# A change to a kernel

A Trainium2 kernel in raw Bass. Each change is traced through the code before it is run; then its result is given, and at the end why.

## The inputs

From the reference program:

~~~python
D_MODEL = 2048
BATCH = 1
SEQ = 256
DEPTH = 2
DIFF_HEADS = 6
DIFF_HD = 64
DIFF_VD = 2 * DIFF_HD
GLA_HEADS = 4
GLA_DK = 64
GLA_DV = 128
GLA_GATE_RANK = 16
GLA_TAU = 16.0
GLA_CHUNK = 64
MLA_HEADS = 6
MLA_Q_RANK = 512
MLA_KV_RANK = 256
MLA_NOPE = 128
MLA_ROPE = 64
MLA_VD = 128
ROPE_THETA = 10000.0
D_FF = 5632
Q_BLOCK = 128
EPS = 1e-6
IN_SPLIT_SIZES = (
    DIFF_HEADS * 2 * DIFF_HD,
    DIFF_HEADS * 2 * DIFF_HD,
    DIFF_HEADS * DIFF_VD,
    GLA_HEADS * GLA_DK,
    GLA_HEADS * GLA_DK,
    GLA_HEADS * GLA_DV,
    GLA_GATE_RANK,
    GLA_HEADS * GLA_DV,
    MLA_Q_RANK,
    MLA_KV_RANK,
    MLA_ROPE,
)
IN_COLS = sum(IN_SPLIT_SIZES)
MIX_WIDTH = DIFF_HEADS * DIFF_VD + GLA_HEADS * GLA_DV + MLA_HEADS * MLA_VD
kernel_name = "hybrid_diffattn_gla_mla_parallel_heads"
_drawn_inputs = setup_inputs
def setup_inputs(seed: int = 0) -> dict:
    key = jax.random.key(seed)
    ks = jax.random.split(key, 24)
    f32 = jnp.float32
    def w(k, shape, fan_in):
        return jax.random.normal(k, shape, f32) * (fan_in ** -0.5)
    def gain(k, shape):
        return 1.0 + 0.02 * jax.random.normal(k, shape, f32)
    return {
        "x": jax.random.normal(ks[0], (BATCH, SEQ, D_MODEL), f32),
        "positions": jnp.broadcast_to(jnp.arange(SEQ, dtype=jnp.int32), (BATCH, SEQ)),
        "attn_norm": gain(ks[1], (DEPTH, D_MODEL)),
        "w_in": w(ks[2], (DEPTH, D_MODEL, IN_COLS), D_MODEL),
        "diff_lambda_q1": 0.1 * jax.random.normal(ks[3], (DEPTH, DIFF_HD), f32),
        "diff_lambda_k1": 0.1 * jax.random.normal(ks[4], (DEPTH, DIFF_HD), f32),
        "diff_lambda_q2": 0.1 * jax.random.normal(ks[5], (DEPTH, DIFF_HD), f32),
        "diff_lambda_k2": 0.1 * jax.random.normal(ks[6], (DEPTH, DIFF_HD), f32),
        "diff_subln": gain(ks[7], (DEPTH, DIFF_VD)),
        "gla_gate_w": w(ks[8], (DEPTH, GLA_GATE_RANK, GLA_HEADS * GLA_DK), GLA_GATE_RANK),
        "gla_gate_b": 0.01 * jax.random.normal(ks[9], (DEPTH, GLA_HEADS * GLA_DK), f32),
        "gla_norm": gain(ks[10], (DEPTH, GLA_DV)),
        "mla_q_norm": gain(ks[11], (DEPTH, MLA_Q_RANK)),
        "mla_w_q_b": w(ks[12], (DEPTH, MLA_Q_RANK, MLA_HEADS * (MLA_NOPE + MLA_ROPE)), MLA_Q_RANK),
        "mla_kv_norm": gain(ks[13], (DEPTH, MLA_KV_RANK)),
        "mla_w_kv_b": w(ks[14], (DEPTH, MLA_KV_RANK, MLA_HEADS * (MLA_NOPE + MLA_VD)), MLA_KV_RANK),
        "w_out": w(ks[15], (DEPTH, MIX_WIDTH, D_MODEL), MIX_WIDTH),
        "ffn_norm": gain(ks[16], (DEPTH, D_MODEL)),
        "w_gate": w(ks[17], (DEPTH, D_MODEL, D_FF), D_MODEL),
        "w_up": w(ks[18], (DEPTH, D_MODEL, D_FF), D_MODEL),
        "w_down": w(ks[19], (DEPTH, D_FF, D_MODEL), D_FF),
        "final_norm": gain(ks[20], (D_MODEL,)),
    }
def setup_inputs(seed=0):
    import zlib
    import numpy as np
    out = dict(_drawn_inputs(seed))
    spreads = {}
    factors = {'diff_subln': 4.107,
     'gla_gate_b': 8.0,
     'gla_norm': 6.468,
     'mla_q_norm': 8.0,
     'mla_kv_norm': 8.0,
     'ffn_norm': 2.921,
     'final_norm': 2.873}
    for name, (base, spread) in spreads.items():
        noise = np.random.default_rng([zlib.crc32(name.encode()), seed]).standard_normal(out[name].shape)
        drawn = base * np.exp(spread * noise) if base else spread * noise
        out[name] = __import__('jax').numpy.asarray(drawn.astype(out[name].dtype))
    for name, factor in factors.items():
        out[name] = (out[name] * factor).astype(out[name].dtype)
    return out
~~~

## The kernel

This version passes the check below. Parts that the changes do not touch are left out, as marked.

~~~python
from contextlib import ExitStack
import numpy as np
import concourse.bass as bass
from concourse import mybir
F32 = mybir.dt.float32
F32R = mybir.dt.float32r
U8 = mybir.dt.uint8
I32 = mybir.dt.int32
ALU = mybir.AluOpType
ACT = mybir.ActivationFunctionType
AX = mybir.AxisListType
P = 128
D_MODEL, SEQ, DEPTH = 2048, 256, 2
# ... lines 14 to 16 left out
ROPE_THETA, D_FF, EPS = 10000.0, 5632, 1e-6
NT = SEQ // P
KT = D_MODEL // P
FT = D_FF // P
NCH = 512
FF_CHUNKS = D_FF // NCH
LEAD = 3
# ... lines 24 to 36 left out
LATE = [(part + g * G3, G3) for g in range(2) for part in (0, DIFF_QK)] + [(2 * DIFF_QK + g * G3, G3) for g in range(2)]
# ... lines 38 to 43 left out
U_FF = U_OUT + 4 * (D_MODEL // NCH)
BODY = 8 + D_MODEL // NCH
U_SECOND = U_FF + 8
U_BODY = U_SECOND + BODY
FIRST_SET = 1
LOOP_FROM = 2
U_PEEL = U_BODY + BODY * (FF_CHUNKS - 1 - LOOP_FROM)
# ... lines 51 to 57 stand in the diff
R_OUT = R_LATE + len(LATE) // 2
R_FF = R_OUT + 2
OUT_KT = [[6, 7, 8, 9], [10, 11, 12, 13], [14, 15, 0, 1], [2, 3, 4, 5]]
LEVELS = [64, 32, 16, 8, 4, 2, 1, 0]
N_LEVELS = 1 + len(LEVELS)
# ... lines 63 to 71 left out
def last_unit(c):
    if c < len(EARLY):
        return max(n for n, (chunk, _) in enumerate(EARLY_UNITS) if chunk == c)
# ... lines 75 to 138 left out
def bank_rounds():
    used = {b: 0 for b in (4, 5, 6, 7)}
    of = {}
    def take(layer, key, banks):
        of[layer, key] = {}
        for b in banks:
            of[layer, key][b] = used[b]
            used[b] += 1
    for layer in range(DEPTH):
# ... lines 148 to 184 left out
SET_CHUNKS = FF_CHUNKS - FIRST_SET
SETS = (0, 3, 4, 6)
PAIRS = (1, 2, 5, 7)
K_SET = len(SETS)
SECOND_SETS, SECOND_PAIRS = (3, 4, 6), (0, 1, 2, 5, 7)
SECOND_TILES = (8, 9), (10, 11), (12, 13), (3, 7), (14, 15)
N_SETS = len(SECOND_SETS) + K_SET * (FF_CHUNKS - LOOP_FROM)
DOWN_BANKS = (4, 6), (5, 7), (0, 1), (2, 3)
TURN_BANKS = 4, 6
# ... lines 194 to 198 left out
def program(nc, x, positions, w_in, w_q_b, w_kv_b, w_out, w_gate, w_up, w_down, gate_w, gains, rows,
            final_norm, consts, levels, causal, out):
    with ExitStack() as ctx:
        def sem(name):
            return ctx.enter_context(nc.semaphore(name))
# ... lines 204 to 212 left out
        def arena(name, shape, dt, word):
            return place(name, shape, dt, arena_at + 4 * word)
# ... lines 215 to 238 left out
        cross = arena("cross", [P, 2, 2, P], F32, A_CROSS)
        gate_z = arena("gate_z", [P, 2, SEQ], F32, A_ATT)
        gate_e = arena("gate_e", [P, 2, SEQ], F32, A_ATT + 2 * SEQ)
        lam_prod = arena("lam_prod", [P, 2 * DIFF_HD], F32, A_CROSS)
        ones = arena("ones", [P, SEQ], F32, A_CROSS)
# ... lines 244 to 251 stand in the diff
        kept = [arena(f"kept{i}", [P, NCH], F32, 32 * SEQ + NCH * i) for i in range(5)]
        sums = [arena(f"sums{i}", [P, 3, NCH], F32, 42 * SEQ + 3 * NCH * i) for i in range(3)]
        sums_lo = [arena(f"sums_lo{i}", [P, 3, NCH], F32R, 42 * SEQ + 3 * NCH * i) for i in range(3)]
        sums_hi = [arena(f"sums_hi{i}", [P, 3, NCH], F32R, 60 * SEQ + 3 * NCH * i) for i in range(3)]
        x_whole = arena("x_whole", [P, 2 * K_SET, SEQ], F32, 60 * SEQ)
# ... lines 257 to 273 left out
        resid = sb("resid", [P, NT, D_MODEL], F32)
# ... lines 275 to 295 left out
        bank = [ctx.enter_context(nc.psum_tensor(f"bank{i}", [P, NCH], F32)) for i in range(8)]
        full = [sem(f"full{s}") for s in range(4)]
        first_in = [sem(f"first_in{k}") for k in range(len(PIECES))]
        warm_made = sem("warm_made")
        first_hi, first_lo = sem("first_hi"), sem("first_lo")
        full_x, hi_made_x, lo_made_x = sem("full_x"), sem("hi_made_x"), sem("lo_made_x")
        hi_made = [sem(f"hi_made{s}") for s in range(4)]
        lo_made = [sem(f"lo_made{s}") for s in range(4)]
        used = [sem(f"used{s}") for s in range(4)]
        acc_out_act = [sem(f"acc_out_act{p}") for p in range(2)]
        acc_out_vec = [sem(f"acc_out_vec{p}") for p in range(2)]
        bank_full = {b: sem(f"bank_full{b}") for b in (4, 5, 6, 7)}
        bank_free = {b: sem(f"bank_free{b}") for b in (4, 5, 6, 7)}
        setup_in, rows_in, halves_made = sem("setup_in"), sem("rows_in"), sem("halves_made")
        consts_in, masks_in, masks_made = sem("consts_in"), sem("masks_in"), sem("masks_made")
        x_in = [sem(f"x_in{c}") for c in range(4)]
# ... lines 312 to 317 stand in the diff
        m_squared, qa_scaled = sem("m_squared"), sem("qa_scaled")
        qa_hi_made = sem("qa_hi_made")
        roped, krt_cleared = sem("roped"), sem("krt_cleared")
        gate_neg, gate_ln, gate_silu = sem("gate_neg"), sem("gate_ln"), sem("gate_silu")
        span_made, decay_made, level_made = sem("span_made"), sem("decay_made"), sem("level_made")
        gla_mixed, diff_mixed = sem("gla_mixed"), sem("diff_mixed")
        masked, exped, probs_made = sem("masked"), sem("exped"), sem("probs_made")
        sums_inverted = sem("sums_inverted")
        lam_dot, lam_exp = sem("lam_dot"), sem("lam_exp")
        silu_made, act_made = sem("silu_made"), sem("act_made")
        turned, ft_hi_made, ft_lo_made = sem("turned"), sem("ft_hi_made"), sem("ft_lo_made")
        xs_raw, xs_hi_made, xs_made = sem("xs_raw"), sem("xs_hi_made"), sem("xs_made")
        sum_chain, sums_made, raw_hi_made = sem("sum_chain"), sem("sums_made"), sem("raw_hi_made")
        first_kept, combined, combine_chain = sem("first_kept"), sem("combined"), sem("combine_chain")
        gate_made, up_made = sem("gate_made"), sem("up_made")
        positions_made, angles, waves = sem("positions_made"), sem("angles"), sem("waves")
        act_chain, vec_chain = sem("act_chain"), sem("vec_chain")
        stored = sem("stored")
# ... lines 336 to 353 left out
        def in_set(n):
            return U_SECOND <= n < U_LAST and (n - U_SECOND) % BODY in sets_of(n)
        def sums_of(n):
            return sets_of(n).index((n - U_SECOND) % BODY) % 3
        def set_index(n):
            q = sets_of(n).index((n - U_SECOND) % BODY)
# ... lines 360 to 372 left out
        def _(sp):
            def load_x(c):
                part = slice(c * NCH, (c + 1) * NCH)
                sp.dma_start(resid[:, :, part], x[:, part].rearrange("(t p) d -> p t d", p=P)).then_inc(x_in[c], 16)
# ... lines 377 to 384 left out
            def load(quad, n, sources, second_first=False):
# ... lines 386 to 388 left out
                sp.wait_ge(used[s], quad + 1)
# ... lines 390 to 395 left out
            def halves_of(w, layer, kts, col, cols):
                kts = list(kts)
                cut = (len(kts) + 1) // 2
                return [w[layer, part[0] * P:(part[-1] + 1) * P, bass.ds(col, cols)] for part in (kts[:cut], kts[cut:])]
            for layer in range(DEPTH):
                def quad(n):
                    return layer * QUADS + n // 4
# ... lines 403 to 425 left out
                for pair in range(2):
                    for i in range(8):
                        n = U_OUT + 8 * pair + i
                        load(quad(n), n, [part for kts in (OUT_KT[i // 2][:2], OUT_KT[i // 2][2:])
                                          for part in [w_out[layer, kts[0] * P:(kts[1] + 1) * P,
                                                             bass.ds((2 * pair + i % 2) * NCH, NCH)]]])
                def load_gate_up(n0, turn, f):
# ... lines 433 to 441 left out
                def load_sets(n0, turn, f):
                    for i in range(8):
                        n = n0 + i
                        s = n % 4
                        sp.wait_ge(used[s], quad(n) + turn + 1)
# ... lines 447 to 473 left out
            sp.wait_ge(act_made, DEPTH * FF_CHUNKS * NT)
# ... lines 475 to 483 left out
        def _(pe):
# ... lines 485 to 488 left out
            for layer in range(DEPTH):
                def need(s, per_layer, k):
                    pe.wait_ge(s, layer * per_layer + k)
# ... lines 492 to 502 left out
                def unit(n, kts, parity, operand, first, last, turn=0, norm=None, midway=()):
# ... lines 504 to 506 left out
                    if not opening:
                        pe.wait_ge(lo_made[s], made(layer * QUADS + n // 4, n) + turn)
# ... lines 509 to 540 left out
                    mm.then_inc(used[s], 1)
# ... lines 542 to 553 left out
                def norm_turn(which, rounds, at=None):
                    at = layer if at is None else at
                    for r in rounds:
                        if at == 0 and which == "norm1":
                            pe.wait_ge(x_in[r // 2], 16)
                        else:
                            pe.wait_ge(x_added, at * X_ADDS + NT * (r // 2 + 1) + (ADDS if which == "norm2" else 0))
# ... lines 561 to 577 left out
                def mla_unit(h, kv):
# ... lines 579 to 583 left out
                    pe.wait_ge(lo_made[s], made(layer * QUADS + n // 4, n))
# ... lines 585 to 604 left out
                    mm.then_inc(used[s], 1)
# ... lines 606 to 669 left out
                def diff_turn(i):
                    g, part = i // 2, i % 2
                    projected_by_now(7 + i)
                    for b, heads in ((6, (0, 1)), (7, (2,))):
                        ps = bank_taken(("diff_turn", i), b)
                        for k, h in enumerate(heads):
                            for t in range(NT):
                                col = part * DIFF_QK + (3 * g + h) * P
# ... lines 678 to 784 left out
                def ff_turn(f, banks):
                    pe.wait_ge(act_made, layer * (FF_CHUNKS * NT) + NT * f + NT)
                    for half, b in enumerate(banks):
                        for i in range(2):
                            for t in range(NT):
                                j = 2 * half + i
                                mm = transpose(bank[b][:, i * SEQ + t * P:i * SEQ + (t + 1) * P],
                                               act_sb[:, t, j * P:(j + 1) * P])
                        mm.then_inc(turned, 1)
# ... lines 794 to 800 stand in the diff
                            acc_taken(half, R_FF)
                        else:
                            pe.wait_ge((silu_made, act_made)[half], layer * (FF_CHUNKS * NT) + NT * f)
                        for u in range(4):
                            unit(n0 + 4 * half + u, range(4 * u, 4 * u + 4), half, normed, u == 0, u == 3,
                                 norm="norm2" if n0 == U_FF and half == 0 else None)
                            if n0 == U_FF and half == 0 and u == 0:
                                norm_turn("norm2", range(KT // 4, KT // 2))
                            if half == 0 and u == 1 and n0 != U_FF:
                                ff_turn(f - 1, TURN_BANKS)
# ... lines 811 to 818 left out
                def set_unit(n, q, f, turn, first, last, own=False):
                    s = n % 4
                    pe.wait_ge(lo_made[s], made(layer * QUADS + n // 4, n) + turn)
# ... lines 822 to 826 left out
                    if first:
                        pe.wait_ge(act_made, layer * (FF_CHUNKS * NT) + NT * f)
                        added(f - 2, 4)
                    product(7, mixed_x[0], summed[1], first or own, last)
                    product(5, mixed_x[2], summed[0], first or own, last)
                    if first:
                        added(f - 2, 6)
                    product(0, token(0, q), raw[0], first, False)
                    product(1, mixed_x[3], raw[2], first, False)
                    if first:
                        added(f - 2, 8)
# ... lines 838 to 841 left out
                    product(6, mixed_x[1], raw[3], first or own, last).then_inc(used[s], 1)
                def pair_unit(n, kts, turn, start, stop, by_token=False):
                    s = n % 4
                    pe.wait_ge(lo_made[s], made(layer * QUADS + n // 4, n) + turn)
                    order = [(i, t) for t in range(NT) for i in range(2)] if by_token else \
                            [(i, t) for i in range(2) for t in range(NT)]
                    for i, t in order:
                        if by_token and (i, t) == (0, 1):
                            pe.wait_ge(act_made, layer * (FF_CHUNKS * NT) + NT)
                        for part in range(2):
                            mm = product(2 * t + part, token(t, kts[i]),
                                         (blocks(w_hi[s])[:, 2 * part + i, :], blocks(w_lo[s])[:, 2 * part + i, :]),
                                         i == 0 and start[2 * t + part], stop and i == 1)
                    mm.then_inc(used[s], 1)
                def gate_up_sets(f, n0, turn=0):
                    for i in range(8):
                        if i in SETS:
                            set_unit(n0 + i, SETS.index(i), f, turn, SETS.index(i) == 0, SETS.index(i) == K_SET - 1)
                        else:
                            m = PAIRS.index(i)
                            pair_unit(n0 + i, (2 * K_SET + 2 * m, 2 * K_SET + 2 * m + 1), turn,
                                      [False] * 3 + [m == 0], m == len(PAIRS) - 1)
                def gate_up_second():
                    n0 = U_SECOND
                    for i in range(8):
                        if i == 0:
                            pe.wait_ge(silu_made, layer * (FF_CHUNKS * NT) + NT)
# ... lines 869 to 874 left out
                        if i == 1:
                            ff_turn(0, TURN_BANKS)
                def down(f, c, n0, turn=0, after_set=True):
# ... lines 878 to 885 left out
                    elif c == 2:
                        if after_set:
                            pe.wait_ge(up_made, layer * SET_CHUNKS + f + 2 - FIRST_SET)
                        else:
                            pe.wait_ge(act_made, layer * (FF_CHUNKS * NT) + NT * (f + 2))
                    n = n0 + c
                    s = n % 4
                    pe.wait_ge(lo_made[s], made(layer * QUADS + n // 4, n) + turn)
                    for k in range(4):
                        for t in range(NT):
                            mm = product(DOWN_BANKS[c][t], tuple(x[0][:, k, t * P:(t + 1) * P] for x in (f_hi, f_lo)),
                                         (blocks(w_hi[s])[:, k, :], blocks(w_lo[s])[:, k, :]), k == 0, k == 3)
                    mm.then_inc(used[s], 1)
                def last_down(f):
                    hidden_in(f)
                    last = layer == DEPTH - 1
                    for t, c in LAST_ORDER[last]:
# ... lines 903 to 908 left out
                        else:
                            pe.wait_ge(lo_made[s], made(layer * QUADS + n // 4, n))
                        b, adds = LAST_BANK[last][t, c]
                        added(f - 1, adds)
                        for k in range(4):
                            mm = product(b, tuple(x[1][:, k, t * P:(t + 1) * P] for x in (f_hi, f_lo)),
# ... lines 915 to 921 stand in the diff
                for c in range(4):
                    down(0, c, U_SECOND + 8)
                added(0, 2)
                ff_turn(1, TURN_BANKS)
                with pe.Fori(LOOP_FROM, FF_CHUNKS - 1) as f:
# ... lines 927 to 929 left out
                    added(f - 1, 2)
                    ff_turn(f, TURN_BANKS)
                gate_up_sets(FF_CHUNKS - 1, U_PEEL)
                for c in range(4):
                    down(FF_CHUNKS - 2, c, U_PEEL + 8)
                    if c == 2:
                        added(FF_CHUNKS - 2, 2)
                        ff_turn(FF_CHUNKS - 1, TURN_BANKS)
                last_down(FF_CHUNKS - 1)
        @block.scalar
        def _(act):
# ... lines 941 to 948 left out
            act.activation(warm[:, :], halves[:, 0:1], ACT.Copy)
            def round_unit(quad, n):
# ... lines 951 to 953 left out
                act.activation(w_hi[s][:, 0:kts * cols], stage[s][:, 0:kts * cols], ACT.Copy).then_inc(hi_made[s], 1)
            def round_first(i):
                n, k, m = PIECES[i]
                part = slice(k * NCH, (k + m) * NCH)
                act.wait_ge(first_in[i], 16)
                act.activation(w_hi[n][:, part], stage[n][:, part], ACT.Copy).then_inc(first_hi, 1)
            for layer in range(DEPTH):
                count[0] = 0
                def need(s, per_layer, k):
                    act.wait_ge(s, layer * per_layer + k)
# ... lines 964 to 966 left out
                def complete(n):
                    need(used[n % 4], QUADS, n // 4 + 2)
                def gain(i):
                    return gain_sb[:, layer, i:i + 1]
                def square(t, c, added, nth):
                    need(x_added, X_ADDS, added)
                    need(squared, 2 * ADDS, nth)
                    act.activation(junk[:, :], resid[:, t, c * NCH:(c + 1) * NCH], ACT.Square,
# ... lines 975 to 978 left out
                def norm_hi(which, rounds, at):
                    g0 = G_ATTN if which == "norm1" else G_FFN
                    for r in rounds:
                        b = norm_bank(at, which, r)
                        act.wait_ge(bank_full[b], ROUND[at, (which, r)][b] + 1)
                        for i in range(2):
                            kt = 2 * r + i
                            act.activation(xt_hi[:, kt, :], bank[b][:, i * SEQ:(i + 1) * SEQ], ACT.Copy,
                                           scale=gain_sb[:, at, g0 + kt:g0 + kt + 1]).then_inc(xt_hi_made, 1)
                def opening():
# ... lines 989 to 995 left out
                    for c in range(4):
# ... lines 997 to 1003 left out
                        for t in range(NT):
# ... lines 1005 to 1007 left out
                            act.activation(junk[:, :], resid[:, t, c * NCH:(c + 1) * NCH], ACT.Square,
# ... lines 1009 to 1013 left out
                def norm2():
                    for r in range(KT // 2):
                        if r in (KT // 4, KT // 4 + 2):
                            n = U_FF + (r - KT // 4) // 2 + 1
                            round_unit(layer * QUADS + n // 4, n)
                        norm_hi("norm2", [r], layer)
                    squares_of(3, ADDS)
                def evac(c):
# ... lines 1022 to 1025 left out
                    act.activation(projected(0, col, cols), bank[2 * (c % 2)][:, 0:cols], ACT.Copy, scale=rstd_x[:, 0:1])\
# ... lines 1027 to 1052 left out
                def gla_turn(_):
                    ps = bank_in(("gla_turn", 0), 6)
                    act.activation(grt[:, :], ps[0:GLA_RANK, 0:SEQ], ACT.Copy).then_inc(bank_free[6], 1)
# ... lines 1056 to 1073 left out
                def rope_turn(_):
                    ps = bank_in(("rope_turn", 0), 4)
                    act.activation(qrt[:, 0:2, :].rearrange("p a b -> p (a b)"), ps[:, :], ACT.Copy)\
# ... lines 1077 to 1079 left out
                    act.activation(krt[0:64, 0, :], ps[0:64, SEQ:2 * SEQ], ACT.Copy)
                    act.activation(krt[64:128, 1, :], ps[64:128, SEQ:2 * SEQ], ACT.Copy)
                    act.activation(qrt[:, 2, :], ps[:, 0:SEQ], ACT.Copy).then_inc(bank_free[5], 1)
                def diff_turn(i):
                    dst = dkt if i % 2 else dqt
                    ps = bank_in(("diff_turn", i), 6)
                    act.activation(dst[:, 0:2, :].rearrange("p a b -> p (a b)"), ps[:, :], ACT.Copy)\
                       .then_inc(bank_free[6], 1)
                def head_exp(j):
# ... lines 1089 to 1093 left out
                    for branch in range(1 if j < MLA_HEADS else 2):
                        for t in range(NT):
                            k = 4 * (j % 2) + 2 * branch + t
                            part = e_of(j)[branch][:, t * P:t * P + (t + 1) * P]
                            last = act.activation(part, part, ACT.Exp, bias=nmx[:, k:k + 1], scale=scale,
                                                  accum_out=esum[:, k:k + 1])
                    last.then_inc(exped, 1)
                def head_turn(j):
                    ps = bank_in(("head_turn", j), 4)
                    act.activation(pt[PT_OF[j]][:, :], ps[:, 0:3 * P], ACT.Copy).then_inc(bank_free[4], 1)
                def mix_turn(kt0):
                    ps = bank_in(("mix_turn", kt0), mix_bank(kt0))
                    hi, _, at = mixed(kt0)
                    act.activation(hi[:, at:at + 2, :].rearrange("p a b -> p (a b)"), ps[:, :], ACT.Copy)\
# ... lines 1108 to 1115 left out
                for n in range(U_FF):
# ... lines 1117 to 1123 left out
                    if (1 if layer == 0 else 0) <= n < U_FF - LEAD + 1:
                        round_unit(layer * QUADS + (n + LEAD) // 4, n + LEAD)
                    if n >= U_OUT and (n - U_OUT) % 8 >= 6 and n < U_FF - 1:
                        squares_of(2 * ((n - U_OUT) // 8) + (n - U_OUT) % 2, ADDS)
                norm2()
                def ff_turn(f, banks, to):
                    for half, b in enumerate(banks):
                        act.wait_ge(turned, layer * (2 * FF_CHUNKS) + 2 * f + half + 1)
                        dst = f_hi[to][:, 2 * half:2 * half + 2, :].rearrange("p a b -> p (a b)")
                        act.activation(dst, bank[b][:, :], ACT.Copy).then_inc(ft_hi_made, 1)
                def prepare(n, turn=0, sets=0, between=None):
                    quad = layer * QUADS + n // 4 + turn
                    if not in_set(n):
                        round_unit(quad, n)
                        if between:
                            between()
                        return
                    s = n % 4
                    act.wait_ge(full[s], made(quad, n) * 32)
                    act.activation(w_hi[s][:, 0:3 * NCH], stage[s][:, 0:3 * NCH], ACT.Copy).then_inc(raw_hi_made, 1)
                    if between:
                        between()
                    act.wait_ge(sums_made, layer * N_SETS + set_index(n) + 1 + sets)
                    act.activation(w_hi[s][:, 3 * NCH:], stage[s][:, 3 * NCH:], ACT.Copy)
                    act.activation(sums_hi[sums_of(n)][:, :, :], sums[sums_of(n)][:, :, :], ACT.Copy).then_inc(hi_made[s], 1)
                def gate_up(f, n0):
                    for i in range(8):
                        prepare(n0 + i + LEAD)
                        if i == 1 and n0 != U_FF:
                            ff_turn(f - 1, TURN_BANKS, 0)
                        if i == 3:
                            if n0 == U_FF:
                                need(rstd_made, len(POW), POW["norm2"] + 1)
                            act.wait_ge(used[3], layer * QUADS + (n0 + 3) // 4 + 2)
# ... lines 1158 to 1160 left out
                        if i == 5 and n0 == U_FF:
                            act.wait_ge(xs_raw, layer + 1)
                            act.activation(xs_hi[:, :, :, :], xs[:, :, :, :], ACT.Copy).then_inc(xs_hi_made, 1)
                def gate_up_sets(f, n0, turn=0, sets=0):
                    for i in range(8):
                        if i == SETS[-1] + 1:
                            act.wait_ge(used[SETS[-1] % 4], layer * QUADS + (n0 + SETS[-1]) // 4 + 2 + turn)
                            act.activation(kept[0][:, :], bank[4][:, :], ACT.Copy).then_inc(first_kept, 1)
                        prepare(n0 + i + LEAD, turn, sets)
                        if n0 == U_SECOND and i == 1:
                            ff_turn(0, TURN_BANKS, 0)
                def silus(f):
                    for t in range(NT):
# ... lines 1174 to 1185 stand in the diff
                with act.Fori(LOOP_FROM, FF_CHUNKS - 1) as f:
                    gate_up_sets(f, U_BODY, 3 * f - 3 * LOOP_FROM, K_SET * f - K_SET * LOOP_FROM)
                    down(f - 1, U_BODY + 8, 3 * f - 3 * LOOP_FROM, K_SET * f - K_SET * LOOP_FROM)
                gate_up_sets(FF_CHUNKS - 1, U_PEEL)
# ... lines 1190 to 1201 stand in the diff
                        round_unit(layer * QUADS + n // 4, n)
                        if c >= 2:
                            norm_hi("norm1", range(2 * c - 4, 2 * c - 2), layer + 1)
                        if c < 3:
                            for t in range(NT):
                                square(t, c, X_ADDS + NT * c + t + 1, 2 * ADDS + NT * c + t)
                    continue
                for t in range(NT):
                    for c in range(4):
                        square(t, c, X_ADDS + 4 * t + c + 1, 2 * ADDS + 4 * t + c)
                    act.wait_ge(rstd_made, DEPTH * len(POW) + t + 1)
                    for i in range(2):
                        act.wait_ge(gain_taken, 2 * t + i + 1)
                        cols = slice((2 + i) * NCH, (3 + i) * NCH)
                        act.activation(xn[:, t, cols], xn[:, t, cols], ACT.Copy, scale=rstd_x[:, t:t + 1])\
# ... lines 1217 to 1219 left out
        def _(pool):
# ... lines 1221 to 1224 left out
            for layer in range(DEPTH):
                def need(s, per_layer, k):
                    pool.wait_ge(s, layer * per_layer + k)
# ... lines 1228 to 1231 left out
                for n in range(U_FF):
                    for name, arg in HOOKS.get(n, []):
# ... lines 1234 to 1236 left out
                            power("gla", 8)
                        if name == "rope_turn":
                            need(span_made, N_LEVELS - 1, N_LEVELS - 1)
                            pool.memset(krt[64:128, 0, :], 0.0)
                            pool.memset(krt[0:64, 1, :], 0.0).then_inc(krt_cleared, 1)
# ... lines 1242 to 1247 stand in the diff
        @block.vector
        def _(vec):
            count = [0]
            def rest_of_unit(quad, n):
                s = n % 4
# ... lines 1253 to 1257 left out
            for i, free in enumerate([*used, *bank_free.values()]):
                vec.memset(mx[:, i:i + 1], 0.0).then_inc(free, 1)
            def rest_of_first(i):
                n, k, m = PIECES[i]
                part = slice(k * NCH, (k + m) * NCH)
                vec.wait_ge(first_hi, i + 1)
                vec.tensor_tensor(w_lo[n][:, part], stage[n][:, part], w_hi[n][:, part].bitcast(F32), ALU.subtract)\
                   .then_inc(first_lo, 1)
            for layer in range(DEPTH):
                count[0] = 0
                def need(s, per_layer, k):
                    vec.wait_ge(s, layer * per_layer + k)
# ... lines 1270 to 1280 left out
                def complete(n):
                    need(used[n % 4], QUADS, n // 4 + 2)
# ... lines 1283 to 1286 left out
                def scaled(n, width, of):
                    vec.tensor_scalar(ms[:, 0:n], of, 1.0 / width, EPS, ALU.mult, ALU.add).then_inc(ms_made, 1)
# ... lines 1289 to 1300 left out
                def mean_square(seen):
                    need(squared, 2 * ADDS, ADDS * seen + ADDS)
                    link(vec.tensor_reduce(ms[:, 0:NT], ssq[:, :, :], AX.X, ALU.add))
                    scaled(NT, D_MODEL, ms[:, 0:NT])
                def opening():
# ... lines 1306 to 1311 left out
                    for c in range(4):
# ... lines 1313 to 1320 left out
                        vec.memset(esum[:, c:c + 1], 1.0).then_inc(x_added, NT)
# ... lines 1322 to 1325 left out
                def norm2():
                    for r in range(KT // 2):
                        if r in (KT // 4, KT // 4 + 2):
                            n = U_FF + (r - KT // 4) // 2 + 1
                            rest_of_unit(layer * QUADS + n // 4, n)
# ... lines 1331 to 1340 left out
                def angles_made(_):
                    inv = k_sb[:, K_INV:K_INV + 32]
                    for t in range(NT):
                        ang, turns = sin_sb[:, t, 0, :], cos_sb[:, t, 0, :]
                        link(vec.tensor_scalar(ang, inv, pos_f[:, t:t + 1], None, ALU.mult))
                        link(vec.tensor_scalar(turns, ang, 1.0 / (2 * np.pi), ROUNDER, ALU.mult, ALU.add))
                        link(vec.tensor_scalar(turns, turns, ROUNDER, None, ALU.subtract))
                        for part in TWO_PI:
                            link(vec.scalar_tensor_tensor(ang, turns, -part, ang, ALU.mult, ALU.add))
                        link(vec.tensor_scalar(ang, ang, 3.1415925, -3.1415925, ALU.min, ALU.max))
                        link(vec.scalar_tensor_tensor(turns, ang, -1.0, ang, ALU.mult, ALU.min))
                        vec.tensor_scalar(turns, turns, float(np.pi / 2), None, ALU.add).then_inc(angles, 1)
                def qa_rms(_):
                    need(m_squared, 4, 4)
                    vec.tensor_scalar(ms[:, 0:2], m_ss[:, 0:2], 1.0 / MLA_Q_RANK, EPS, ALU.mult, ALU.add)
                    vec.tensor_scalar(ms[:, 2:4], m_ss[:, 2:4], 1.0 / MLA_KV_RANK, EPS, ALU.mult, ALU.add)\
# ... lines 1357 to 1572 left out
                def add_to_resid(c, parity, n):
                    complete(n)
                    for t in range(NT):
                        part = resid[:, t, c * NCH:(c + 1) * NCH]
                        vec.tensor_tensor(part, bank[2 * parity + t][:, :], part, ALU.add)\
                           .then_inc(x_added, 1)
                if layer == 0:
                    opening()
                for n in range(U_FF):
# ... lines 1582 to 1591 left out
                    if (1 if layer == 0 else 0) <= n < U_FF - LEAD + 1:
                        rest_of_unit(layer * QUADS + (n + LEAD) // 4, n + LEAD)
                norm2()
                def ff_turn(f, banks, to):
                    for half, b in enumerate(banks):
                        vec.wait_ge(turned, layer * (2 * FF_CHUNKS) + 2 * f + half + 1)
                        vec.wait_ge(ft_hi_made, layer * (2 * FF_CHUNKS) + 2 * f + half + 1)
                        at = slice(2 * half, 2 * half + 2)
                        vec.tensor_tensor(f_lo[to][:, at, :].rearrange("p a b -> p (a b)"), bank[b][:, :],
                                          f_hi[to][:, at, :].rearrange("p a b -> p (a b)").bitcast(F32), ALU.subtract)\
                           .then_inc(ft_lo_made, 1)
                def prepare(n, turn=0, sets=0, between=None):
                    quad = layer * QUADS + n // 4 + turn
                    if not in_set(n):
                        if between:
                            between()
                        rest_of_unit(quad, n)
                        return
                    s = n % 4
                    k = layer * N_SETS + set_index(n) + sets
                    w, x = stage[s][:, :].rearrange("p (b n) -> p b n", b=4), sums[sums_of(n)]
                    vec.wait_ge(full[s], made(quad, n) * 32)
                    vec.tensor_tensor(x[:, 0:2, :], w[:, 1:3, :], w[:, 3:4, :].to_broadcast([P, 2, NCH]), ALU.add)\
                       .then_inc(sum_chain, 1)
                    vec.wait_ge(sum_chain, 2 * k + 1)
                    vec.tensor_tensor(w[:, 3, :], x[:, 0, :], w[:, 2, :], ALU.add).then_inc(sum_chain, 1)
                    vec.wait_ge(sum_chain, 2 * k + 2)
                    vec.tensor_tensor(x[:, 2, :], w[:, 3, :], w[:, 0, :], ALU.add).then_inc(sums_made, 1)
                    if between:
                        between()
                    vec.wait_ge(sums_made, k + 1)
                    vec.wait_ge(raw_hi_made, k + 1)
                    vec.tensor_tensor(w_lo[s][:, 0:3 * NCH], stage[s][:, 0:3 * NCH], w_hi[s][:, 0:3 * NCH].bitcast(F32),
                                      ALU.subtract)
                    vec.wait_ge(hi_made[s], made(quad, n))
                    vec.tensor_tensor(w_lo[s][:, 3 * NCH:], stage[s][:, 3 * NCH:], w_hi[s][:, 3 * NCH:].bitcast(F32),
                                      ALU.subtract)
                    vec.tensor_tensor(sums_lo[sums_of(n)][:, :, :], x[:, :, :], sums_hi[sums_of(n)][:, :, :].bitcast(F32),
                                      ALU.subtract).then_inc(lo_made[s], 1)
                def mixed_tokens():
                    link(vec.tensor_tensor(x_whole[:, :, :], xt_hi[:, 0:2 * K_SET, :].bitcast(F32),
                                           xt_lo[:, 0:2 * K_SET, :].bitcast(F32), ALU.add))
                    part = {(t, h): x_whole[:, K_SET * h:K_SET * (h + 1), t * P:(t + 1) * P]
                            for t in range(NT) for h in range(2)}
                    link(vec.tensor_tensor(xs[:, 0, :, :], part[1, 1], part[0, 1], ALU.subtract))
                    link(vec.tensor_tensor(xs[:, 1, :, :], part[1, 0], xs[:, 0, :, :], ALU.subtract))
                    vec.tensor_tensor(xs[:, 2, :, :], part[1, 1], part[1, 0], ALU.subtract)
                    vec.tensor_tensor(xs[:, 3, :, :], part[0, 0], xs[:, 1, :, :], ALU.subtract).then_inc(xs_raw, 1)
                def gate_up(f, n0):
                    for i in range(8):
                        if i < 7:
                            prepare(n0 + i + LEAD)
# ... lines 1644 to 1650 left out
                        if i == 7:
                            need(rstd_made, len(POW), POW["norm2"] + 1)
                            vec.wait_ge(used[3], layer * QUADS + (n0 + 7) // 4 + 2)
                            for t in range(NT):
                                vec.wait_ge(silu_made, layer * (FF_CHUNKS * NT) + f * NT + t + 1)
# ... lines 1656 to 1658 left out
                            prepare(n0 + i + LEAD)
                def combine(f, n0, turn):
                    k = layer * SET_CHUNKS + f - FIRST_SET
                    vec.wait_ge(used[SETS[-1] % 4], layer * QUADS + (n0 + SETS[-1]) // 4 + 2 + turn)
# ... lines 1663 to 1666 left out
                    vec.tensor_tensor(gate1[:, :], bank[7][:, :], both[:, :], ALU.add).then_inc(combine_chain, 1)
                    vec.tensor_tensor(up0[:, :], bank[5][:, :], both[:, :], ALU.add)
                    vec.wait_ge(combine_chain, k + 1)
                    vec.tensor_tensor(up1[:, :], bank[5][:, :], gate1[:, :], ALU.add).then_inc(combined, 1)
                def activate(f, n0, turn):
                    k = layer * SET_CHUNKS + f - FIRST_SET
                    vec.wait_ge(used[3], layer * QUADS + (n0 + 7) // 4 + 2 + turn)
                    vec.wait_ge(combined, 2 * k + 2)
                    vec.tensor_tensor(kept[0][:, :], bank[0][:, :], kept[0][:, :], ALU.add).then_inc(gate_made, 1)
                    vec.tensor_tensor(kept[2][:, :], bank[2][:, :], kept[2][:, :], ALU.subtract).then_inc(gate_made, 1)
                    vec.tensor_tensor(kept[3][:, :], bank[1][:, :], kept[3][:, :], ALU.add)
                    vec.tensor_tensor(kept[4][:, :], bank[3][:, :], kept[4][:, :], ALU.add).then_inc(up_made, 1)
                    vec.wait_ge(up_made, k + 1)
                    for t in range(NT):
                        vec.wait_ge(silu_made, layer * (FF_CHUNKS * NT) + f * NT + t + 1)
                        vec.scalar_tensor_tensor(act_sb[:, t, :], kept[3 + t][:, :], rstd_x[:, t:t + 1], act_sb[:, t, :],
                                                 ALU.mult, ALU.mult).then_inc(act_made, 1)
                def gate_up_sets(f, n0, turn=0, sets=0):
                    for i in range(8):
                        if i == SETS[-1] + 1:
                            combine(f, n0, turn)
# ... lines 1688 to 1709 stand in the diff
                        need(down_made, 4, c + 1)
                    else:
                        complete(n)
                    part = resid[:, t, c * NCH:(c + 1) * NCH]
                    vec.tensor_tensor(part, bank[LAST_BANK[layer == DEPTH - 1][t, c][0]][:, :], part, ALU.add)\
                       .then_inc(x_added, 1)
                def last_down():
                    for c in range(4):
# ... lines 1718 to 1721 left out
                        n = U_LAST + c + LEAD
                        rest_of_unit(layer * QUADS + n // 4, n)
                def gained(t, c):
                    cols = slice(c * NCH, (c + 1) * NCH)
                    vec.wait_ge(x_added, DEPTH * X_ADDS + 4 * t + c + 1)
                    vec.tensor_tensor(xn[:, t, cols], resid[:, t, cols], last_gain[:, cols], ALU.mult).then_inc(gain_taken, 1)
                def finish(t):
                    vec.wait_ge(squared, 2 * ADDS * DEPTH + 4 * t + 4)
                    vec.tensor_reduce(ms[:, t:t + 1], ssq[:, t, :], AX.X, ALU.add).then_inc(vec_chain, 1)
                    vec.wait_ge(vec_chain, DEPTH * VEC_LINKS + t + 1)
                    vec.tensor_scalar(ms[:, t:t + 1], ms[:, t:t + 1], 1.0 / D_MODEL, EPS, ALU.mult, ALU.add)\
                       .then_inc(ms_made, 1)
                    vec.wait_ge(rstd_made, DEPTH * len(POW) + t + 1)
                    for c in range(2):
                        cols = slice(c * NCH, (c + 1) * NCH)
                        vec.scalar_tensor_tensor(xn[:, t, cols], resid[:, t, cols], rstd_x[:, t:t + 1], last_gain[:, cols],
# ... lines 1738 to 1747 left out
                gate_up_sets(1, U_SECOND)
                down(0, U_SECOND + 8)
                with vec.Fori(LOOP_FROM, FF_CHUNKS - 1) as f:
                    gate_up_sets(f, U_BODY, 3 * f - 3 * LOOP_FROM, K_SET * f - K_SET * LOOP_FROM)
                    down(f - 1, U_BODY + 8, 3 * f - 3 * LOOP_FROM, K_SET * f - K_SET * LOOP_FROM)
                gate_up_sets(FF_CHUNKS - 1, U_PEEL)
# ... lines 1754 to 1761 stand in the diff
                           .then_inc(lo_made_x, 1)
# ... lines 1763 to 1770 stand in the diff
                else:
                    finish_down()
def build(nc, shapes):
    aps = {name: nc.dram_tensor(f"in_{name}", shape, dt, kind="ExternalInput").ap() for name, (shape, dt) in shapes.items()}
    out = nc.dram_tensor("out_0_dram", (SEQ, D_MODEL), F32, kind="ExternalOutput").ap()
# ... lines 1776 to 1785 left out
    for layer in range(DEPTH):
# ... lines 1787 to 1814 left out
~~~

## The check

Each version is built for the chip and then run in the instruction-level simulator with its race detector on. The run must end, and the outputs must be finite and agree with the reference within bounds. A version can fail by a data race, a semaphore race, a deadlock, NaN or inf, wrong values, a read of memory that it has not written, or a refusal by the build. The simulator fills memory that was never written with NaN and refuses most reads of bytes that still belong to an earlier tile.

## Change 1, to the kernel above

~~~diff
--- before.py
+++ after.py
@@ -51,7 +51,8 @@
 U_LAST = U_PEEL + BODY
 UNITS = U_LAST + D_MODEL // NCH
 ADDS = NT * (D_MODEL // NCH)
-X_ADDS = ADDS * (1 + FF_CHUNKS)
+X_ADDS = 2 * ADDS
+COPIES = ADDS * (FF_CHUNKS - 1)
 QUADS = UNITS // 4
 R_MLA = len(EARLY) // 2
 R_LATE = R_MLA + MLA_PAIRS
@@ -244,8 +245,9 @@
         e = [arena(f"e{i}", [P, 3 * P], F32, at) for i, at in enumerate((A_E1, A_E2, A_ATT, A_ATT + 3 * P))]
         pt = [arena(f"pt{i}", [P, 3 * P], F32, at) for i, at in enumerate((A_PT, A_KL, A_KL + 3 * P))]
         xn = arena("xn", [P, NT, D_MODEL], F32, 16 * SEQ)
-        f_hi = [arena(f"f_hi{i}", [P, 4, SEQ], F32R, 4 * SEQ * (2 * i)) for i in range(2)]
-        f_lo = [arena(f"f_lo{i}", [P, 4, SEQ], F32R, 4 * SEQ * (2 * i + 1)) for i in range(2)]
+        f_hi = [arena(f"f_hi{i}", [P, 4, SEQ], F32R, 16 * SEQ * i) for i in range(2)]
+        f_lo = [arena(f"f_lo{i}", [P, 4, SEQ], F32R, 4 * SEQ + 16 * SEQ * i) for i in range(2)]
+        part_sum = [arena(f"part_sum{i}", [P, NCH], F32, 8 * SEQ + NCH * i) for i in range(4)]
         xs_hi = arena("xs_hi", [P, 4, K_SET, P], F32R, 16 * SEQ)
         xs_lo = arena("xs_lo", [P, 4, K_SET, P], F32R, 24 * SEQ)
         xs = arena("xs", [P, 4, K_SET, P], F32, 24 * SEQ)
@@ -312,6 +314,8 @@
         squared = sem("squared")
         x_added = sem("x_added")
         down_made = sem("down_made")
+        part_out = sem("part_out")
+        part_added = [sem(f"part_added{i}") for i in range(4)]
         ms_made, rstd_made = sem("ms_made"), sem("rstd_made")
         xn_act, xn_vec, gain_taken = sem("xn_act"), sem("xn_vec"), sem("gain_taken")
         xt_hi_made = sem("xt_hi_made")
@@ -794,7 +798,7 @@
                 def hidden_in(f):
                     pe.wait_ge(ft_lo_made, layer * (2 * FF_CHUNKS) + 2 * f + 2)
                 def added(f, n):
-                    pe.wait_ge(x_added, layer * X_ADDS + 2 * ADDS + f * ADDS + n)
+                    pe.wait_ge(part_out, layer * COPIES + f * ADDS + n)
                 def gate_up(f, n0):
                     for half in range(2):
                         if n0 == U_FF:
@@ -915,7 +919,7 @@
                                          (blocks(hi)[:, k, :], blocks(lo)[:, k, :]), k == 0, k == 3)
                         mm.then_inc(used[s] if t else down_made, 1)
                         if not last and t == 1 and c >= 2:
-                            added(f, 4)
+                            need(x_added, X_ADDS, 2 * ADDS + 4)
                             norm_turn("norm1", range(2 * c - 4, 2 * c - 2), layer + 1)
                 gate_up(0, U_FF)
                 gate_up_second()
@@ -1174,12 +1178,25 @@
                         act.wait_ge(gate_made, layer * (SET_CHUNKS * NT) + NT * (f - FIRST_SET) + t + 1)
                         act.activation(act_sb[:, t, :], kept[2 * t][:, :], ACT.Silu, scale=rstd_x[:, t:t + 1])\
                            .then_inc(silu_made, 1)
+                def copy_out(c, n0, chunk, turn=0):
+                    n = n0 + c
+                    act.wait_ge(used[n % 4], layer * QUADS + n // 4 + 2 + turn)
+                    for t in range(NT):
+                        i = c % 2 * 2 + t
+                        before = 16 * (2 * layer * (FF_CHUNKS - 1)) + chunk * 32 + c // 2 * 16
+                        if not (layer == 0 and n0 == U_SECOND + 8 and c < 2):
+                            act.wait_ge(part_added[i], before)
+                        act.activation(part_sum[i][:, :], bank[DOWN_BANKS[c][t]][:, :], ACT.Copy).then_inc(part_out, 1)
                 def down(f, n0, turn=0, sets=0, after_set=True):
+                    def between():
+                        copy_out(3, n0, f, turn)
+                        ff_turn(f + 1, TURN_BANKS, 0)
                     for c in range(4):
                         if c == 0 and after_set:
                             silus(f + 1)
-                        prepare(n0 + c + LEAD, turn, sets,
-                                (lambda: ff_turn(f + 1, TURN_BANKS, 0)) if c == 3 else None)
+                        if c:
+                            copy_out(c - 1, n0, f, turn)
+                        prepare(n0 + c + LEAD, turn, sets, between if c == 3 else None)
                 gate_up(0, U_FF)
                 gate_up_sets(1, U_SECOND)
                 down(0, U_SECOND + 8)
@@ -1190,12 +1207,15 @@
                 for c in range(4):
                     if c == 0:
                         silus(FF_CHUNKS - 1)
+                    else:
+                        copy_out(c - 1, U_PEEL + 8, FF_CHUNKS - 2)
                     if c == 1 and layer == DEPTH - 1:
                         act.wait_ge(full_x, 32)
                         act.activation(w_hi_x[:, :], stage_x[:, :], ACT.Copy).then_inc(hi_made_x, 1)
                     prepare(U_PEEL + 8 + c + LEAD)
                     if c == 2:
                         ff_turn(FF_CHUNKS - 1, TURN_BANKS, 1)
+                copy_out(3, U_PEEL + 8, FF_CHUNKS - 2)
                 if layer < DEPTH - 1:
                     for c in range(4):
                         n = U_LAST + c + LEAD
@@ -1242,6 +1262,15 @@
                         if name == "diff_rms":
                             power(f"diff{arg}", 6)
                 power("norm2", NT, rstd_x)
+                def add_part(f, c):
+                    for t in range(NT):
+                        i = c % 2 * 2 + t
+                        pool.wait_ge(part_out, layer * COPIES + f * ADDS + NT * c + t + 1)
+                        pool.dma_start(resid[:, t, c * NCH:(c + 1) * NCH], part_sum[i][:, :], accum_op=ALU.add)\
+                            .then_inc(part_added[i], 16)
+                for f in range(FF_CHUNKS - 1):
+                    for c in range(4):
+                        add_part(f, c)
             for t in range(NT):
                 pool.wait_ge(ms_made, DEPTH * len(POW) + t + 1)
                 pool.tensor_tensor(rstd_x[:, t:t + 1], ms[:, t:t + 1], halves[:, t:t + 1], ALU.pow).then_inc(rstd_made, 1)
@@ -1688,22 +1717,12 @@
                         prepare(n0 + i + LEAD, turn, sets)
                         if n0 == U_SECOND and i == 1:
                             ff_turn(0, TURN_BANKS, 0)
-                def add_down(c, n0, turn=0):
-                    n = n0 + c
-                    vec.wait_ge(used[n % 4], layer * QUADS + n // 4 + 2 + turn)
-                    for t in range(NT):
-                        part = resid[:, t, c * NCH:(c + 1) * NCH]
-                        vec.tensor_tensor(part, bank[DOWN_BANKS[c][t]][:, :], part, ALU.add).then_inc(x_added, 1)
                 def down(f, n0, turn=0, sets=0, after_set=True):
-                    def between():
-                        add_down(3, n0, turn)
-                        ff_turn(f + 1, TURN_BANKS, 0)
                     for c in range(4):
                         if c == 0 and after_set:
                             activate(f + 1, n0 - 8, turn)
-                        if c:
-                            add_down(c - 1, n0, turn)
-                        prepare(n0 + c + LEAD, turn, sets, between if c == 3 else None)
+                        prepare(n0 + c + LEAD, turn, sets,
+                                (lambda: ff_turn(f + 1, TURN_BANKS, 0)) if c == 3 else None)
                 def add_last(t, c):
                     n = U_LAST + c
                     if t == 0:
@@ -1754,8 +1773,6 @@
                 for c in range(4):
                     if c == 0:
                         activate(FF_CHUNKS - 1, U_PEEL, 0)
-                    else:
-                        add_down(c - 1, U_PEEL + 8)
                     if c == 1 and layer == DEPTH - 1:
                         vec.wait_ge(hi_made_x, 1)
                         vec.tensor_tensor(w_lo_x[:, :], stage_x[:, :], w_hi_x[:, :].bitcast(F32), ALU.subtract)\
@@ -1763,8 +1780,8 @@
                     if c == 3:
                         ff_turn(FF_CHUNKS - 1, TURN_BANKS, 1)
                     prepare(U_PEEL + 8 + c + LEAD)
-                add_down(3, U_PEEL + 8)
-                vec.wait_ge(x_added, layer * X_ADDS + X_ADDS)
+                for i in range(4):
+                    vec.wait_ge(part_added[i], 32 * (layer + 1) * (FF_CHUNKS - 1))
                 assert count[0] == VEC_LINKS, count[0]
                 if layer < DEPTH - 1:
                     last_down()
~~~

### Trace

1. The hunks in order.
- Constants: `X_ADDS` goes from 96 to 16; `COPIES` is 80.
- Arena: `f_hi[1]`, `f_lo[1]` move; four `part_sum` tiles are new.
- Semaphores: `part_out` and `part_added[0..3]` are new.
- PE: `added` waits on `part_out`; the layer-end wait becomes `need(x_added, X_ADDS, 2 * ADDS + 4)`.
- ACT: `copy_out` moves the `DOWN_BANKS` (4,6),(5,7),(0,1),(2,3) into `part_sum`, in `down` and in the peeled part.
- Pool: `add_part` issues accumulating DMAs into `resid`.
- Vector: `add_down` is removed in `down` and in the peel; four `part_added` waits replace the `x_added` wait.

2. Does `x_added` still count right? The opening gives 8 and the output projection 8. The chunk adds have gone and the last down gives 8. Layer 0's last adds run from 16 to 24. `need(x_added, 16, 20)` gives 20 in layer 0, the fourth last add. In layer 1 the count is 24+8 = 32 before the last adds. `DEPTH * X_ADDS` = 32, so `gained(0, c)` asks for 33 + c, the last add of (0, c). ACT's `square` in the last layer asks for 16+16+4t+c+1, the same numbers. The counts agree.

3. `part_out`: each chunk gives 8, ten chunks give 80 = `COPIES`. `added(f - 1, 2)` for f=2 asks for 8+2, which is chunk 1's c=0 pair, the copies out of banks 4 and 6. Then `ff_turn` writes 4 and 6. In `last_down`, `added(9, adds)` asks for at most 80 in layer 0 and 160 in layer 1. The old numbers had the same spacing, with the reader now on ACT. These waits close bank reuse.

4. `part_added` values. Slot i = c%2*2+t serves c and c+2. Its first copy in layer 0 (chunk 0, c<2) needs no wait. At chunk 0, c=2, `before` is 16. At chunk 5, c=0, it is 160 after ten DMAs. At chunk 9, c=2, it is 304 after nineteen. In layer 1, chunk 0, c=0 it is 320 after twenty. The end wait is 32·10 = 320, then 640. Each slot has at most one DMA in flight because the next `part_out` for it follows ACT's wait, so no partial counts mix.

5. Can two accumulates meet on the same `resid` bytes? The DMA for (f+1, c) follows a `part_out` that came after the slot's (f, c+2) DMA landed. ACT had made that copy only after (f, c) landed. So they are ordered. The Trainium skill requires accumulate DMAs to be issued from GpSimd, and this one is; both ends are SBUF and fp32. Vector's last adds follow the four `part_added` waits, so they do not overlap an accumulate.

6. Deadlock? ACT's c=1 step waits for down unit 0, whose halves were prepared three units earlier. The c=3 `between` runs `copy_out(3)` and then `ff_turn`. PE runs down 3, then `added(f-1,2)` (copy made at c=1), then the transposes. In the peel, ACT's `ff_turn` at c=2 needs PE's `added(9,2)`, met by `copy_out(0)` at c=1. Pool reaches `add_part` after `power("norm2", NT, rstd_x)`, which FFN activation already needs. It leaves after chunk 9. No cycle shows.

7. Arena ranges in words, SEQ=256. `f_hi[0]` is 0..4·SEQ and `f_lo[0]` is 4..8. `part_sum` is 8·SEQ + 512i, so 8..16. That range was `f_hi[1]`/`f_lo[1]` before. The next layer's writers into it come after Vector's `part_added` wait through the last adds and norm1, and the printed lines show nothing else live there in the FFN.

8. `f_hi[1]` is now 16..20·SEQ and `f_lo[1]` 20..24·SEQ. `xs_hi` is 16..24·SEQ (4·4·128 = 2048 words). Is it still read when `f_hi[1]` is written? The writer is `ff_turn(FF_CHUNKS - 1, TURN_BANKS, 1)`, behind `turned`, which PE raises after every set unit of `U_PEEL`. The skill says matmuls complete in program order, so this closes.

9. `xn` is `[P, NT, D_MODEL]` at 16·SEQ, so 16..32·SEQ. Its token half t=0 is 16..24·SEQ, exactly `f_hi[1]` plus `f_lo[1]`. Before the change those were at 8..16, apart from `xn`. Who writes `xn[:, 0, ...]`, and when?
- `gained(0, c)` waits only for `x_added` ≥ 32+c+1. For c=2 it writes words 20..22·SEQ, inside `f_lo[1]`.
- `finish(0)` writes columns 0..1023, which are 16..20·SEQ, all of `f_hi[1]`, after `squared` shows the four t=0 chunks.
- ACT rescales columns 1024..2047 after `rstd_made`.

10. Who reads `f_hi[1]`, `f_lo[1]` then? `last_down` on PE reads `x[1][:, k, t * P:(t + 1) * P]`. For t=1 that is words 128..255 of each k block, inside the ranges of step 9. Unit (t=0, c) raises `down_made` and (t=1, c) raises `used[s]`. `add_last` takes t=0 on `need(down_made, 4, c + 1)`, so the t=0 adds need no t=1 matmul. ACT's last-layer order (`for t` outside, `for c` inside, numbers 4t+c+1) shows that all four t=0 adds precede the t=1 adds.

11. Could something hold the `xn` writes back until PE is done? The waits printed in `gained` and `finish` for t=0 name 4·0+c+1, `squared` +4, `vec_chain` +1 and `rstd_made` +1. None covers (1, 0)..(1, 3). The body of the vector `finish_down` and the value of `LAST_ORDER` are left out. A Vector order putting every t=1 add before `gained(0, ...)` would save it. In the printed structure Vector may write `f_lo[1]`/`f_hi[1]` bytes while PE is still to read them for t=1.

12. Layer 0 has no such clash, since `xn` is written only at the end. Next-layer writes into 16..24·SEQ follow later projection units on PE, behind its last down.

13. Weighing: counts, slots, accumulates and bank hand-offs close. The moved `f_hi[1]`/`f_lo[1]` collide with `xn` in the last layer's tail, with no wait between PE's t=1 reads and the t=0 writes of Vector and ACT. The race detector would be expected to report that before values are compared; wrong values are the lesser alternative. What remains uncertain is the unseen order in `finish_down`.

Verdict before the run: it fails with a data race (chance of passing: 14 in 100).

### Result

The version failed with a data race.

~~~text
RaceCondition: Single-core race (core 0)
WRITE(xn_88) without proper synchronization with prior op READ(f_lo1_92) which is PE instruction #10437, but this WRITE is only synchronized with PE instructions through #10434.
Prior Instruction I-8790 :  PE Matmult out=[dt.float32@bank6_set:[[512, 128], [1, 512]]] in=[dt.float32r@w_hi_x_117_set:[[2048, 128], [1, 512]], dt.float32r@f_lo1_92_set:[[1024, 128], [1, 128]]] start_tensor_calc=False stop_tensor_calc=False tile_size=(128, 128) tile_position=(0, 0) 
Current Instruction I-13023 : DVE TensorTensor wait:S[x_added]>=35 out=[dt.float32@xn_88_set+1024:[[4096, 128], [1, 512]]] in=[dt.float32@resid_set+1024:[[4096, 128], [1, 512]], dt.float32@last_gain_120_set+1024:[[2048, 128], [1, 512]]] op=AluOpType.mult  update:S[gain_taken]++1
  Fil
~~~

## Trying a fix

Steps 9 to 11 found this fault. The message's `WRITE(xn_88)` at +1024 behind `x_added` >= 35 is `gained(0, 2)`, and `READ(f_lo1_92)` by PE #10437 is a `last_down` matmul, while the synchronization reaches only PE #10434. A repair must give `xn` bytes that are dead by then. The four `part_added` waits free 8..16·SEQ, and PE's order behind `down_made` frees `f_hi[0]` and `f_lo[0]`.

~~~diff
--- before.py
+++ after.py
@@ -245,5 +245,5 @@
         e = [arena(f"e{i}", [P, 3 * P], F32, at) for i, at in enumerate((A_E1, A_E2, A_ATT, A_ATT + 3 * P))]
         pt = [arena(f"pt{i}", [P, 3 * P], F32, at) for i, at in enumerate((A_PT, A_KL, A_KL + 3 * P))]
-        xn = arena("xn", [P, NT, D_MODEL], F32, 16 * SEQ)
+        xn = arena("xn", [P, NT, D_MODEL], F32, 0)
         f_hi = [arena(f"f_hi{i}", [P, 4, SEQ], F32R, 16 * SEQ * i) for i in range(2)]
         f_lo = [arena(f"f_lo{i}", [P, 4, SEQ], F32R, 4 * SEQ + 16 * SEQ * i) for i in range(2)]
~~~

`xn` then fills 0..16·SEQ, over `f_hi[0]`, `f_lo[0]` and `part_sum`, and stays apart from both tiles that `last_down` reads. PE's last `down` precedes every `down_made`, and Vector has waited for all accumulating DMAs. ACT rescales only behind `gain_taken`. The arena does not grow and no count changes. The risk is a left-out use of `xn` or a left-out tile, likely `last_gain`, in those words; that seems small. Chance of passing: 86 in 100.

The patched version passed the check.

The run confirms that `xn` at word 0 removes the reported race and that no left-out use of 0..16·SEQ trips the check; the patched version was not run on a chip. It cures the fault by giving the writes dead bytes, adds no wait and keeps the whole change. The try says that a repair must do this, but a wait that covers PE's last overlapping read would also order the writes. The forecast named left-out tiles as its risk; that none of them clashes with `xn` there rests on the pass, not on printed lines. The lines show no second place to mend.

## Why change 1 failed

The deciding rule comes from the message and the code: a write must be ordered after all earlier reads of its bytes, and here, where PE reads and Vector writes with no barrier between, that takes a wait that covers those reads. The count that `gained` waits for proves only that the token-0 adds so far are done, not that PE has finished with the hidden tiles. Before the change those tiles held 8..16·SEQ, disjoint from `xn`. A chip could be harmed: the skill's overview says that engines run in parallel and that unsynchronized access is a real hazard.

The trace in hindsight. The verdict before the run was right. Step 9 decided it: its count for c = 2 and its words 20..22·SEQ fit the reported write. Steps 10, 11 and 13 were too narrow: they name only PE's reads for t=1, whereas the printed read has no offset and is a k = 0, t = 0 read, likely of the unit for (0, 3). Step 11 left open an order in `finish_down` that would save it; the message shows that none did. That the counts, accumulates and PSUM hand-offs closed in steps 2 to 6 is supported by the patched version passing with them unchanged.

To carry over. When a change moves an aliased arena tile, compute its word range against every tile of the arena up to the kernel's tail, and check that each overlapping write is ordered after the last earlier read or write of its bytes, not just after the first few results.
